# A change to a kernel

A Trainium2 kernel in Tile. Each change is traced through the code before it is run; then its result is given, and at the end why.

## The inputs

From the reference program:

~~~python
D_MODEL = 1024
BATCH = 1
SEQ = 1024
DEPTH = 1
D_A = 1024
N_HEADS = 4
HEAD_DIM = D_A // N_HEADS
QK_CONV = 4
CHUNK = 64
D_B = 1024
DW_K = 31
EPS = 1e-6
SPLIT_SIZES = (D_A, D_A, D_A, D_A, N_HEADS, N_HEADS, D_A,
               2 * D_B, D_B,
               D_MODEL, D_MODEL)
N_PROJ = int(sum(SPLIT_SIZES))
SPLIT_POINTS = tuple(int(s) for s in np.cumsum(SPLIT_SIZES)[:-1])
kernel_name = "hybrid_mlstm_conformer_conv_gated_merge"
_first_inputs = setup_inputs
_narrow_inputs = setup_inputs
_drawn_inputs = setup_inputs
def setup_inputs(seed: int = 0) -> dict:
    key = jax.random.key(seed)
    ks = jax.random.split(key, 16)
    L = DEPTH
    nrm = lambda k, shape, scale: jax.random.normal(k, shape, jnp.float32) * scale
    f_bias = jnp.tile(jnp.linspace(3.0, 6.0, N_HEADS, dtype=jnp.float32), (L, 1))
    b_if = jnp.concatenate([nrm(ks[3], (L, N_HEADS), 0.1),
                            f_bias + nrm(ks[4], (L, N_HEADS), 0.1)], axis=-1)
    return {
        "x": nrm(ks[0], (BATCH, SEQ, D_MODEL), 1.0),
        "norm_g": 1.0 + nrm(ks[1], (L, D_MODEL), 0.02),
        "w_in": nrm(ks[2], (L, D_MODEL, N_PROJ), D_MODEL ** -0.5),
        "b_if": b_if,
        "conv_qk_w": nrm(ks[5], (L, QK_CONV, 2 * D_A), QK_CONV ** -0.5),
        "conv_qk_b": nrm(ks[6], (L, 2 * D_A), 0.02),
        "mhn_g": 1.0 + nrm(ks[7], (L, D_A), 0.02),
        "dw_w": nrm(ks[8], (L, DW_K, D_B), DW_K ** -0.5),
        "dw_b": nrm(ks[9], (L, D_B), 0.02),
        "ln_g": 1.0 + nrm(ks[10], (L, D_B), 0.02),
        "ln_b": nrm(ks[11], (L, D_B), 0.02),
        "w_pa": nrm(ks[12], (L, D_A, D_MODEL), D_A ** -0.5),
        "w_pb": nrm(ks[13], (L, D_B, D_MODEL), D_B ** -0.5),
        "w_out": nrm(ks[14], (L, D_MODEL, D_MODEL), D_MODEL ** -0.5),
        "final_g": 1.0 + nrm(ks[15], (D_MODEL,), 0.02),
    }
def setup_inputs(seed=0):
    import zlib
    import numpy as np
    out = dict(_first_inputs(seed))
    spreads = {}
    factors = {'norm_g': 5.851,
     'conv_qk_b': 200.0,
     'mhn_g': 140.405,
     'dw_b': 7.698,
     'ln_g': 133.176,
     'ln_b': 126.552,
     'final_g': 23.367}
    for name, (base, spread) in spreads.items():
        noise = np.random.default_rng([zlib.crc32(name.encode()), seed]).standard_normal(out[name].shape)
        drawn = base * np.exp(spread * noise) if base else spread * noise
        out[name] = __import__('jax').numpy.asarray(drawn.astype(out[name].dtype))
    for name, factor in factors.items():
        out[name] = (out[name] * factor).astype(out[name].dtype)
    return out
def setup_inputs(seed=0):
    out = dict(_narrow_inputs(seed))
    wider = {'mhn_g': 4.65, 'ln_g': 4.65, 'ln_b': 4.67, 'final_g': 3.21}
    for name, times in wider.items():
        mean = out[name].mean()
        out[name] = (mean + times * (out[name] - mean)).astype(out[name].dtype)
    return out
def setup_inputs(seed=0):
    import zlib
    import numpy as np
    out = dict(_drawn_inputs(seed))
    spreads = {}
    factors = {}
    for name, (base, spread) in spreads.items():
        noise = np.random.default_rng([zlib.crc32(name.encode()), seed]).standard_normal(out[name].shape)
        drawn = base * np.exp(spread * noise) if base else spread * noise
        out[name] = __import__('jax').numpy.asarray(drawn.astype(out[name].dtype))
    for name, factor in factors.items():
        out[name] = (out[name] * factor).astype(out[name].dtype)
    return out
~~~

## The kernel

This version passes the check below.

~~~python
from contextlib import ExitStack, nullcontext
from itertools import chain, islice
import concourse.bass as bass
import concourse.tile as tile
from concourse import mybir
from concourse.masks import make_identity
from concourse._compat import with_exitstack
F32 = mybir.dt.float32
F32R = mybir.dt.float32r
AF = mybir.ActivationFunctionType
ALU = mybir.AluOpType
PSUM = bass.MemoryType.PSUM
DRAM = bass.MemoryType.DRAM
P = 128
S = 1024
D = 1024
KT = D // P
TT = S // P
H = 4
DH = 256
CS = 256
NC = S // CS
KQ = 4
KD = 31
EPS = 1e-6
BIG = 1e30
PASSES = ((0, 0), (0, 1), (1, 0))
LATER = 1200
VW = DH + 2
VN = DH + 2 * H
Q0, K0, V0, O0, IF0, ZA0, GA0_, GB0_, ZB0, MA0, MB0 = (
    0, 1024, 2048, 3072, 4096, 4104, 5128, 6152, 7176, 8200, 9224)
DMA_LOW = "tsb"
ORDER = ("q0 mb0 k0 ma0 gb1 ga1 q1 o0 za0 k1 mb1 gb2 ga2 ma1 q2 o1 za1 k2 gb3 ga3 mb2 q3 o2 za2 k3 ma2 "
         "zb0 zb1 zb2 zb3 o3 za3 mb3 ma3")
LN_AT = 27
@with_exitstack
def kernel_body(ctx: ExitStack, tc: tile.TileContext, x, norm_g, w_in, b_if, conv_qk_w, conv_qk_b,
                      mhn_g, dw_w, dw_b, ln_g, ln_b, w_pa, w_pb, w_out, final_g, out):
    nc = tc.nc
    x, out = x[0], out[0]
    w_in, w_pa, w_pb, w_out = w_in[0], w_pa[0], w_pb[0], w_out[0]
    def pool(name, bufs=1, **kw):
        cm = tc.tile_pool(name=name, bufs=bufs, **kw)
        return cm, cm.__enter__()
    def close(cm):
        cm.__exit__(None, None, None)
    cpool = ctx.enter_context(tc.tile_pool(name="cpool", bufs=1))
    dpool = ctx.enter_context(tc.tile_pool(name="dpool", bufs=1, space=DRAM))
    ms_cm, ms_pool = pool("ms_pool", bufs=4, space=PSUM)
    pj_cm, pj_pool = pool("pj_pool", bufs=2, space=PSUM)
    state = {"pj": pj_pool, "ms": ms_pool, "tail": None}
    def pj(name):
        return state["pj"].tile([P, S], F32, tag="pj", name=name)
    def ms(name, shape=None):
        return state["ms"].tile(shape or [P, 512], F32, tag="ms", name=name)
    dram = lambda name, shape: dpool.tile(shape, F32, name=name)
    c_dram, q_dram, k_dram, g_dram, u_dram, oa_dram, sga_dram, sgb_dram, m1_dram, z_dram = (
        dram(n, [KT, P, S]) for n in ("c_dram", "q_dram", "k_dram", "g_dram", "u_dram", "oa_dram", "sga_dram", "sgb_dram", "m1_dram", "z_dram"))
    v_dram = dram("v_dram", [H, S, DH])
    s1_dram = dram("s1_dram", [P, S])
    r_dram = dram("r_dram", [H, S])
    ac_dram = dram("ac_dram", [H, NC])
    mu_dram = dram("mu_dram", [2, TT, P])
    ident = cpool.tile([P, P], F32, name="ident")
    make_identity(nc, ident)
    ones = cpool.tile([P, 2], F32, name="ones")
    nc.gpsimd.memset(ones, 1.0)
    half = cpool.tile([P, TT], F32, name="half")
    nc.gpsimd.memset(half, -0.5)
    bif = cpool.tile([H, 2], F32, name="bif")
    par = cpool.tile([P, 112], F32, name="par")
    dww = cpool.tile([P, 2 * 124], F32, name="dww")
    cols = cpool.tile([P, TT, 4, H], F32, name="cols")
    acb = cpool.tile([P, H, NC], F32, name="acb")
    cw = lambda k, t: par[:, k * 16 + t:k * 16 + t + 1]
    cb = lambda t: par[:, 64 + t:65 + t]
    mg = lambda t: par[:, 80 + t:81 + t]
    db = lambda t: par[:, 88 + t:89 + t]
    lg = lambda t: par[:, 96 + t:97 + t]
    lb = lambda t: par[:, 104 + t:105 + t]
    dw = lambda k, t: dww[:, k * KT + t:k * KT + t + 1]
    def split(hi, lo, src):
        ins = nc.scalar.copy(hi, src)
        nc.vector.tensor_tensor(lo, src, hi.bitcast(F32), op=ALU.subtract)
        return ins
    def mm3(ps, pairs, first=True, last=True, lo_last=False):
        todo = [(a[p], b[q]) for a, b in pairs for p, q in PASSES]
        if lo_last:
            todo = [(a[p], b[q]) for p, q in PASSES for a, b in pairs]
        for j, (a, b) in enumerate(todo):
            nc.tensor.matmul(ps, a, b, start=(first and j == 0), stop=(last and j == len(todo) - 1))
    hb_cm, hb_pool = pool("hb_pool", side="right", reuse_waits="tile")
    hb = hb_pool.tile([P, 4, 2, 4, 512], F32R, name="hb")
    wq_cm, wq = pool("wq", side="right", reuse_waits="tile")
    def hpair(k, sl):
        hf, a = divmod(sl.start, 512)
        b = a + sl.stop - sl.start
        blk = 2 * hf + k // 4
        return hb[:, blk, 0, k % 4, a:b], hb[:, blk, 1, k % 4, a:b]
    jobs = []
    def load_v(n, l):
        h, r = jobs[n]["h"], jobs[n]["rawv"]
        rows = slice(l * 4 * P, (l + 1) * 4 * P)
        nc.sync.dma_start(r[:, l, :, 0:DH],
                          w_in[rows, V0 + h * DH:V0 + (h + 1) * DH].rearrange("(k p) c -> p k c", p=P))
        if h == 0:
            nc.sync.dma_start(r[:, l, :, DH:VN],
                              w_in[rows, IF0:IF0 + 2 * H].rearrange("(k p) c -> p k c", p=P))
    def load(n):
        if n < len(jobs) and "raw" not in jobs[n]:
            j = jobs[n]
            if n == 0:
                raw = state["st"].tile([P, 8 * VN], F32, name="raw0")
            else:
                raw = wq.tile([P, 4 * 512], F32, tag="raw", name=f"raw{n}", bufs=2)
            j["raw"] = raw
            if j["kind"] == "v":
                j["nv"] = VN if n == 0 else DH
                j["rawv"] = raw.rearrange("p (l k c) -> p l k c", l=2, k=4)
                if n:
                    load_v(n, 0)
                    load_v(n, 1)
            else:
                r = raw.rearrange("p (b k c) -> p b k c", b=4, k=4)
                j["rawb"] = raw.rearrange("p (b n) -> p b n", b=4)
                for b, (t, l) in enumerate(((1, 0), (0, 0), (0, 1), (1, 1))):
                    c0 = j["c"][t]
                    nc.sync.dma_start(r[:, b, :, :], w_in[l * 4 * P:(l + 1) * 4 * P, c0:c0 + P].rearrange(
                        "(k p) c -> p k c", p=P))
    def halves(n, tag):
        return [wq.tile([P, 2 * 512], F32R, tag=x, name=f"{x}{n}{tag}", bufs=4) for x in ("hi", "lo")]
    def prep_v(n, l):
        j = jobs[n]
        load(n)
        two = halves(n, l) if n else [state["st"].tile([P, 4 * VN], F32R, name=f"{x}0_{l}") for x in ("hi", "lo")]
        hi, lo = [t.rearrange("p (k c) -> p k c", k=4) for t in two]
        split(hi, lo, j["rawv"][:, l])
        j[l] = (hi, lo)
    def prep(n):
        if n >= len(jobs):
            return
        j = jobs[n]
        if j["kind"] == "v":
            for l in range(2):
                prep_v(n, l)
                yield
            return
        raw = j["rawb"]
        def pair(tag, src):
            nb = src.shape[1]
            hi, lo = [t[:, 0:nb * 512].rearrange("p (b n) -> p b n", b=nb) for t in halves(n, tag)]
            if tag in DMA_LOW and not j["plain"]:
                nc.scalar.copy(hi, src)
                nc.scalar.activation(lo, hi.bitcast(F32), AF.Copy, scale=-1.0)
                nc.gpsimd.dma_start(lo, src, accum_op=ALU.add)
            else:
                split(hi, lo, src)
            return [tuple(t[:, b].rearrange("p (k c) -> p k c", k=4) for t in (hi, lo)) for b in range(nb)]
        if j["plain"]:
            a21, a11 = pair("a", raw[:, 0:2])
            yield
            a12, a22 = pair("b", raw[:, 2:4])
            j["w"] = ((a11, a12), (a21, a22))
            return
        yield
        a11, a12 = pair("a", raw[:, 1:3])
        sm = [wq.tile([P, 2, 512], F32, tag="sum", name=f"sum{n}_{i}", bufs=2) for i in range(2)]
        nc.vector.tensor_tensor(sm[0][:, 0], raw[:, 0], raw[:, 3], op=ALU.add)
        nc.vector.tensor_tensor(sm[0][:, 1], sm[0][:, 0], raw[:, 1], op=ALU.add)
        yield
        s1, s2 = pair("t", sm[0])
        nc.vector.tensor_tensor(sm[1][:, 0], raw[:, 0], raw[:, 1], op=ALU.add)
        nc.vector.tensor_tensor(sm[1][:, 1], sm[0][:, 1], raw[:, 2], op=ALU.add)
        yield
        s3, s4 = pair("s", sm[1])
        yield
        (a22,) = pair("b", raw[:, 3:4])
        j["w"] = (a11, a12, s1, s2, s3, s4, a22)
    def startup(st_pool):
        gr = st_pool.tile([1, D], F32, name="gr")
        one_row = st_pool.tile([1, P], F32, name="one_row")
        nc.gpsimd.memset(one_row, 1.0)
        xts, evac, scaled = {}, {}, {}
        after = lambda ins: tc.issue_after(ins.ins) if ins is not None else nullcontext()
        def load_x(t):
            if t < TT:
                xts[t] = st_pool.tile([P, D], F32, tag="xt", name=f"xt{t}", bufs=4)
                nc.sync.dma_start(xts[t], x[t * P:(t + 1) * P, :])
        load_x(0)
        nc.sync.dma_start(gr, norm_g[0:1, :])
        load(0)
        load_v(0, 0)
        load_x(1)
        load_v(0, 1)
        load_x(2)
        ng = [ms("ng0"), ms("ng1")]
        for hf in range(2):
            nc.tensor.matmul(ng[hf], one_row, gr[:, hf * 512:(hf + 1) * 512], start=True, stop=True)
        for t in range(TT):
            load_x(t + 3)
            xt = xts.pop(t)
            sq = st_pool.tile([P, D], F32, tag="sq", name=f"sq{t}")
            ss = st_pool.tile([P, 1], F32, tag="ss", name=f"ss{t}", bufs=2)
            with after(evac.get(t - 2)):
                nc.scalar.activation(sq, xt, AF.Square, accum_out=ss)
            rs = st_pool.tile([P, 1], F32, tag="rs", name=f"rs{t}", bufs=2)
            with after(scaled.get(t - 1)):
                nc.vector.tensor_scalar(rs, ss, 1.0 / D, EPS, op0=ALU.mult, op1=ALU.add)
            nc.gpsimd.tensor_tensor(rs, rs, half[:, 0:1], op=ALU.pow)
            hn = st_pool.tile([P, D], F32, tag="hn", name=f"hn{t}", bufs=2)
            for hf in range(2):
                hs = slice(hf * 512, (hf + 1) * 512)
                scaled[t] = nc.vector.scalar_tensor_tensor(hn[:, hs], xt[:, hs], rs, ng[hf], op0=ALU.mult, op1=ALU.mult)
            ps = pj(f"xT{t}")
            for k in range(KT):
                nc.tensor.transpose(ps[:, k * P:(k + 1) * P], hn[:, k * P:(k + 1) * P], ident)
            if t < 2:
                with after(scaled[t]):
                    prep_v(0, t)
            hv = hb[:, 2 * (t // 4):2 * (t // 4) + 2, :, :, (t % 4) * P:(t % 4 + 1) * P]
            psv = ps.rearrange("p (l k c) -> p l k c", l=2, k=4)
            evac[t] = split(hv[:, :, 0], hv[:, :, 1], psv)
            yield
    def load_params(st_pool):
        ra = st_pool.tile([112, P], F32, name="ra")
        nc.sync.dma_start(ra[0:64, :], conv_qk_w[0].rearrange("k (t p) -> (k t) p", p=P))
        for r0, n, src in ((64, 16, conv_qk_b), (80, 8, mhn_g), (88, 8, dw_b), (96, 8, ln_g), (104, 8, ln_b)):
            nc.sync.dma_start(ra[r0:r0 + n, :], src[0].rearrange("(t p) -> t p", p=P))
        nc.sync.dma_start(bif, b_if[0].rearrange("(j h) -> h j", h=H))
        rd = st_pool.tile([124, 2, P], F32, name="rd")
        dsrc = dw_w[0].rearrange("k (t p) -> (k t) p", p=P)
        for j in range(2):
            nc.sync.dma_start(rd[:, j, :], dsrc[j * 124:(j + 1) * 124, :])
        ps = ms("par_ps")
        nc.tensor.transpose(ps[:, 0:112], ra, ident[0:112, 0:112])
        for j in range(2):
            nc.tensor.transpose(ps[:, 112 + j * 124:112 + (j + 1) * 124], rd[:, j, :], ident[0:124, 0:124])
        nc.vector.tensor_copy(par, ps[:, 0:112])
        nc.vector.tensor_copy(dww, ps[:, 112:360])
    ift = cpool.tile([P, TT, 2 * H], F32, name="ift")
    def v_job(n, h):
        j = jobs[n]
        nv = DH if h else VN
        v_rows = v_dram[h].rearrange("(g t p) c -> g p t c", g=2, p=P)
        def wpair(k):
            hi, lo = j[k // 4]
            return hi[:, k % 4, :], lo[:, k % 4, :]
        if h == 0:
            for t in range(TT):
                if t:
                    state["start"](t + 1)
                if t % 4 == 0:
                    vt = state["st"].tile([P, 4, DH], F32, tag="vt", name=f"vt0_{t}", bufs=2)
                ps = ms(f"v0_{t}")
                sl = slice(t * P, (t + 1) * P)
                mm3(ps[:, 0:nv], [(hpair(k, sl), wpair(k)) for k in range(KT)], lo_last=t < 2)
                nc.scalar.copy(vt[:, t % 4, :], ps[:, 0:DH])
                nc.vector.tensor_copy(ift[:, t, :], ps[:, DH:nv])
                if t % 4 == 3:
                    nc.sync.dma_start(v_rows[t // 4], vt)
                yield
            return
        for g in ((1, 0) if h == H - 1 else (0, 1)):
            vt = state["tmp"].tile([P, 4, DH], F32, tag="tmp", name=f"vt{h}_{g}", bufs=5)
            for i in range(4):
                t = g * 4 + i
                if i % 2 == 0:
                    ps = state["qb"].tile([P, 2, DH], F32, tag="qb", name=f"v{h}_{t}")
                mm3(ps[:, i % 2, :], [(hpair(k, slice(t * P, (t + 1) * P)), wpair(k)) for k in range(KT)])
                yield
                if i % 2:
                    nc.scalar.copy(vt[:, i - 1:i + 1, :], ps)
            nc.sync.dma_start(v_rows[g], vt)
    def gates():
        g_cm, gp = pool("gp", reuse_waits="tile")
        row = lambda n: gp.tile([H, S], F32, name=n)
        ir, fr, ab, e, u, w = (row(n) for n in ("ir", "fr", "ab", "er", "ur", "wr"))
        st = gp.tile([P, S], F32, name="gst")
        nc.gpsimd.memset(st, 0.0)
        on = gp.tile([H, NC, CS], F32, name="onr")
        nc.gpsimd.memset(on, 1.0)
        nc.gpsimd.memset(on[:, :, 0:1], 0.0)
        for j, dst in ((0, ir), (1, fr)):
            for hf in range(2):
                ps = ms(f"ifT{j}{hf}")
                for t in range(4):
                    nc.tensor.transpose(ps[0:H, t * P:(t + 1) * P], ift[:, hf * 4 + t, j * H:(j + 1) * H], ident)
                nc.scalar.activation(dst[:, hf * 512:(hf + 1) * 512], ps[0:H, :], AF.Identity, bias=bif[:, j:j + 1])
        nc.scalar.activation(ab, fr, AF.Abs)
        nc.scalar.activation(e, ab, AF.Exp, scale=-1.0)
        nc.vector.tensor_scalar(u, e, 1.0, None, op0=ALU.add)
        nc.scalar.activation(ab, u, AF.Ln)
        nc.vector.tensor_scalar(w, u, -1.0, None, op0=ALU.add)
        nc.vector.tensor_tensor(w, e, w, op=ALU.subtract)
        nc.vector.reciprocal(u, u)
        nc.vector.tensor_tensor(w, w, u, op=ALU.mult)
        nc.vector.tensor_tensor(ab, ab, w, op=ALU.add)
        lf = fr
        nc.vector.scalar_tensor_tensor(lf, fr, 0.0, ab, op0=ALU.min, op1=ALU.subtract)
        m, b = ab, w
        nc.vector.tensor_tensor_scan(m, lf, ir, 0.0, op0=ALU.add, op1=ALU.max)
        nc.vector.tensor_tensor_scan(b, on.rearrange("p c s -> p (c s)"), lf, 0.0, op0=ALU.mult, op1=ALU.add)
        R = e
        nc.vector.tensor_tensor(R, b, m, op=ALU.subtract)
        nc.sync.dma_start(r_dram, R)
        C = u
        nc.vector.tensor_tensor(C, ir, b, op=ALU.subtract)
        nc.vector.tensor_copy(st[0:H, :], C)
        for c in range(NC):
            sl = slice(c * CS, (c + 1) * CS)
            if c:
                nc.scalar.activation(st[32:32 + H, sl], R[:, sl], AF.Exp, bias=m[:, c * CS - 1:c * CS])
            if c < NC - 1:
                nc.scalar.activation(st[64:64 + H, sl], C[:, sl], AF.Exp, bias=R[:, (c + 1) * CS - 1:(c + 1) * CS])
        nc.scalar.activation(st[96:96 + H, :], m, AF.Exp, scale=-1.0)
        yield
        for hf in range(2):
            ps = ms(f"gT{hf}")
            for t in range(4):
                nc.tensor.transpose(ps[:, t * P:(t + 1) * P], st[:, (hf * 4 + t) * P:(hf * 4 + t + 1) * P], ident)
            nc.vector.tensor_copy(cols[:, hf * 4:hf * 4 + 4],
                                  ps.rearrange("p (t q y) -> p t q y", t=4, q=4)[:, :, :, 0:H])
        ac = gp.tile([H, NC], F32, name="ac_s")
        nc.vector.tensor_copy(ac, st[32:32 + H, :].rearrange("p (c s) -> p c s", c=NC)[:, :, CS - 1:CS].rearrange(
            "p c s -> p (c s)"))
        nc.sync.dma_start(ac_dram, ac)
        nc.sync.dma_start(acb.rearrange("p h c -> p (h c)"),
                          ac_dram.rearrange("h c -> (h c)").unsqueeze(0).broadcast_to([P, H * NC]))
        close(g_cm)
    def sums(ext):
        later = []
        for k in range(4):
            r = wq.tile([P, 4 * 512], F32, tag="raw", name=f"tr{k}", bufs=2).rearrange("p (b n) -> p b n", b=4)
            nc.vector.tensor_tensor(r, hb[:, :, 0, k, :].bitcast(F32), hb[:, :, 1, k, :].bitcast(F32), op=ALU.add)
            if k % 2 == 0:
                t1 = wq.tile([P, 2, 512], F32, tag="sum", name=f"t1_{k}", bufs=2)
                later.append(t1)
            u = t1[:, k % 2]
            t3 = wq.tile([P, 4 * 512], F32, tag="raw", name=f"t3_{k}", bufs=2).rearrange("p (b n) -> p b n", b=4)[:, 0:3]
            nc.vector.tensor_tensor(u, r[:, 0], r[:, 2], op=ALU.subtract)
            nc.vector.tensor_tensor(t3[:, 0], r[:, 3], r[:, 2], op=ALU.subtract)
            nc.vector.scalar_tensor_tensor(t3[:, 1], u, -1.0, r[:, 3], op0=ALU.mult, op1=ALU.subtract)
            nc.vector.scalar_tensor_tensor(t3[:, 2], t3[:, 1], -1.0, r[:, 1], op0=ALU.mult, op1=ALU.subtract)
            split(ext[:, :, 0, k, :], ext[:, :, 1, k, :], t3)
            yield
        for k in (0, 2):
            split(hb[:, 2, 0, k:k + 2, :], hb[:, 2, 1, k:k + 2, :], later[k // 2])
        yield
    def product(ps, a, b, first, last):
        for k in range(4):
            for p, q in PASSES:
                nc.tensor.matmul(ps, a[p][:, k, :], b[:, q, k, :], start=(first and k == 0 and p == 0 and q == 0),
                                 stop=(k == 3 and p == 1), skip_group_check=True)
    def quad(n, dst, emit):
        j = jobs[n]
        bank = lambda name: state["qb"].tile([P, 512], F32, tag="qb", name=f"{name}{n}")
        if j["plain"]:
            for t in range(2):
                for hf in range(2):
                    ps = bank(f"c{t}{hf}")
                    for l in range(2):
                        product(ps, j["w"][t][l], hb[:, 2 * hf + l], l == 0, l == 1)
                        yield
                    emit(t, hf, ps, False)
            return
        ext = state["ext"]
        b11, b21, t1, b22 = (hb[:, i] for i in range(4))
        t3, t2, t4 = (ext[:, i] for i in range(3))
        a11, a12, s1, s2, s3, s4, a22 = j["w"]
        X, Z = bank("x"), bank("z")
        product(X, a11, b11, True, False)
        yield
        if state["tail"]:
            state["tail"]()
        nc.scalar.copy(dst(0, 0), X)
        product(Z, s1, t1, True, False)
        yield
        nc.scalar.copy(dst(1, 1), Z)
        product(X, s2, t2, False, False)
        yield
        nc.scalar.copy(dst(0, 1), X)
        W = bank("w")
        product(W, a12, b21, True, True)
        yield
        nc.vector.tensor_tensor(dst(0, 0), W, dst(0, 0), op=ALU.add)
        emit(0, 0, dst(0, 0), False)
        product(X, s3, t3, False, False)
        yield
        nc.vector.scalar_tensor_tensor(dst(1, 1), X, -1.0, dst(1, 1), op0=ALU.mult, op1=ALU.subtract)
        emit(1, 1, dst(1, 1), False)
        product(Z, s4, b22, False, True)
        yield
        nc.vector.tensor_tensor(dst(0, 1), Z, dst(0, 1), op=ALU.add)
        emit(0, 1, dst(0, 1), False)
        def tail():
            product(X, a22, t4, False, True)
            emit(1, 0, X, True)
        state["tail"] = tail
    HF = (slice(0, 512), slice(512, 1024))
    sgn = lambda neg: -1.0 if neg else 1.0
    def pairs_of(tags, n, bufs=5):
        return [state["tmp"].tile([P, S], F32, tag="tmp", name=f"{tags}{n}_{t}", bufs=bufs) for t in range(2)]
    def act_job(n, func, store=None, keep=None, by=None):
        t = pairs_of("f", n)
        seen = [0, 0]
        def emit(j, hf, src, neg):
            nc.scalar.activation(t[j][:, HF[hf]], src, func, scale=sgn(neg))
            seen[j] += 1
            if seen[j] == 2:
                if by:
                    b = by(j)
                    nc.vector.tensor_tensor(t[j], t[j], b, op=ALU.mult)
                if store:
                    (nc.sync if by else nc.scalar).dma_start(store(j), t[j])
        if keep:
            state[keep] = t
        return quad(n, lambda j, hf: t[j][:, HF[hf]], emit)
    def qk_job(n, h, which):
        raw = pairs_of("qr", n)
        acc = pairs_of("qa", n)
        seen = [0, 0]
        def conv(j):
            t = which * 8 + h * 2 + j
            nc.scalar.activation(acc[j], raw[j], AF.Identity, bias=cb(t), scale=cw(KQ - 1, t))
            for s in range(1, KQ):
                nc.vector.scalar_tensor_tensor(acc[j][:, s:], raw[j][:, 0:S - s], cw(KQ - 1 - s, t), acc[j][:, s:],
                                               op0=ALU.mult, op1=ALU.add)
            nc.scalar.activation(acc[j], acc[j], AF.Silu)
            nc.scalar.dma_start((q_dram, k_dram)[which][2 * h + j], acc[j])
        dst = lambda j, hf: raw[j][:, HF[hf]]
        def emit(j, hf, src, neg):
            if neg:
                nc.scalar.activation(dst(j, hf), src, AF.Copy, scale=sgn(neg))
            seen[j] += 1
            if seen[j] == 2:
                conv(j)
        return quad(n, dst, emit)
    def glu_job(n, c0):
        cv = state["cv"]
        us = []
        for j in range(2):
            u = cv.tile([P, KD - 1 + S], F32, tag="u", name=f"u{c0 + j}", bufs=2)
            nc.gpsimd.memset(u[:, 0:KD - 1], 0.0)
            us.append(u)
        seen = [0, 0]
        dst = lambda j, hf: us[j][:, KD - 1 + hf * 512:KD - 1 + (hf + 1) * 512]
        def conv(c, u):
            acc = cv.tile([P, S], F32, tag="acc", name=f"acc{c}", bufs=1)
            with tc.high_priority(offset=-LATER):
                nc.vector.tensor_scalar(acc, u[:, 0:S], dw(0, c), db(c), op0=ALU.mult, op1=ALU.add)
                for k in range(1, KD):
                    nc.vector.scalar_tensor_tensor(acc, u[:, k:k + S], dw(k, c), acc, op0=ALU.mult, op1=ALU.add)
                nc.sync.dma_start(c_dram[c], acc)
                if c == 0:
                    nc.sync.dma_start(s1_dram, acc)
                else:
                    nc.gpsimd.dma_start(s1_dram, acc, accum_op=ALU.add)
        def emit(j, hf, src, neg):
            sg = state["sg"][j][:, HF[hf]]
            if neg:
                nc.vector.scalar_tensor_tensor(dst(j, hf), src, -1.0, sg, op0=ALU.mult, op1=ALU.mult)
            else:
                nc.vector.tensor_tensor(dst(j, hf), src, sg, op=ALU.mult)
            seen[j] += 1
            if seen[j] == 2:
                conv(c0 + j, us[j])
        return quad(n, dst, emit)
    def add(name, fn, base, i, plain=False):
        n = len(jobs)
        jobs.append(dict(kind="q", name=name, c=(base + 2 * i * P, base + (2 * i + 1) * P),
                         plain=plain, fn=fn))
        return n
    def add_v(h):
        jobs.append(dict(kind="v", h=h, name="v", fn=lambda n: v_job(n, h)))
    kinds = dict(
        q=(Q0, lambda i: lambda n: qk_job(n, i, 0)),
        k=(K0, lambda i: lambda n: qk_job(n, i, 1)),
        o=(O0, lambda i: lambda n: act_job(n, AF.Sigmoid, keep="gate")),
        za=(ZA0, lambda i: lambda n: act_job(n, AF.Silu, store=lambda j: g_dram[2 * i + j],
                                             by=lambda j: state["gate"][j])),
        gb=(GB0_, lambda i: lambda n: act_job(n, AF.Sigmoid, keep="sg")),
        ga=(GA0_, lambda i: lambda n: glu_job(n, 2 * i)),
        mb=(MB0, lambda i: lambda n: act_job(n, AF.Sigmoid, store=lambda j: sgb_dram[2 * i + j])),
        ma=(MA0, lambda i: lambda n: act_job(n, AF.Sigmoid, store=lambda j: sga_dram[2 * i + j])),
        zb=(ZB0, lambda i: lambda n: act_job(n, AF.Silu, store=lambda j: z_dram[2 * i + j])))
    def add_q(name):
        base, fn = kinds[name[:-1]]
        i = int(name[-1])
        add(name, fn(i), base, i, plain=name in ("gb0", "ga0"))
    add_v(0)
    add_q("gb0")
    add_q("ga0")
    for h in range(1, H):
        add_v(h)
    for name in ORDER.split():
        add_q(name)
    def token_stat(acc, n):
        ps = ms(f"tstat{n}")
        for t in range(TT):
            nc.tensor.matmul(ps[:, 2 * t:2 * t + 2], acc[:, t * P:(t + 1) * P], ones, start=True, stop=True)
        st = lns.tile([P, TT], F32, name=f"tst{n}")
        return ps[:, 0:2 * TT].rearrange("p (t o) -> p t o", o=2)[:, :, 0:1].rearrange("p t o -> p (t o)"), st
    def to_row(st, n, dst):
        ps = ms(f"trow{n}")
        nc.tensor.transpose(ps[0:TT, 0:P], st, ident)
        rw = lns.tile([TT, P], F32, tag="rw", name=f"rw{n}", bufs=1)
        nc.vector.tensor_copy(rw, ps[0:TT, 0:P])
        nc.sync.dma_start(mu_dram[n], rw)
        nc.sync.dma_start(dst, mu_dram[n].rearrange("t p -> (t p)").unsqueeze(0).broadcast_to([P, S]))
    def load_c(c, n):
        if c >= KT:
            return None, None
        ct = state["cv"].tile([P, KD - 1 + S], F32, tag="u", name=f"ct{n}_{c}", bufs=2)[:, 0:S]
        nc.sync.dma_start(ct, c_dram[c])
        z = None
        if n:
            z = state["tmp"].tile([P, S], F32, tag="tmp", name=f"z{c}", bufs=5)
            nc.sync.dma_start(z, z_dram[c])
        return ct, z
    def layer_norm():
        sv = lns.tile([P, S], F32, name="sv")
        s1 = state["cv"].tile([P, KD - 1 + S], F32, tag="u", name="s1", bufs=2)[:, 0:S]
        nc.sync.dma_start(s1, s1_dram)
        yield
        ps, st = token_stat(s1, 0)
        nc.vector.tensor_scalar(st, ps, 1.0 / D, None, op0=ALU.mult)
        yield
        mu = state["cv"].tile([P, S], F32, tag="acc", name="mu", bufs=1)
        to_row(st, 0, mu)
        yield
        yield
        ahead = load_c(0, 0)
        for c in range(KT):
            ct = ahead[0]
            ahead = load_c(c + 1, 0)
            nc.vector.tensor_tensor(ct, ct, mu, op=ALU.subtract)
            if c == 0:
                nc.scalar.activation(sv, ct, AF.Square)
            else:
                nc.scalar.activation(ct, ct, AF.Square)
                nc.vector.tensor_tensor(sv, sv, ct, op=ALU.add)
            yield
        yield
        ps, st = token_stat(sv, 1)
        nc.vector.tensor_scalar(st, ps, 1.0 / D, EPS, op0=ALU.mult, op1=ALU.add)
        nc.gpsimd.tensor_tensor(st, st, half, op=ALU.pow)
        yield
        to_row(st, 1, sv)
        yield
        ahead = load_c(0, 1)
        for c in range(KT):
            ct, z = ahead
            ahead = load_c(c + 1, 1)
            nc.vector.tensor_tensor(ct, ct, mu, op=ALU.subtract)
            nc.vector.tensor_tensor(ct, ct, sv, op=ALU.mult)
            nc.scalar.activation(ct, ct, AF.Silu, bias=lb(c), scale=lg(c))
            nc.vector.tensor_tensor(z, z, ct, op=ALU.mult)
            nc.sync.dma_start(u_dram[c], z)
            yield
    def run_job(n, *others):
        load(n + 1)
        side = [prep(n + 1) if n + 1 < len(jobs) else iter(()), *others]
        for step, _ in enumerate(jobs[n]["fn"](n)):
            if step > 1:
                for g in side:
                    next(g, None)
        for _ in side[0]:
            pass
    st_cm, st_pool = pool("st_pool", reuse_waits="tile")
    warm = ms("warm")
    for _ in range(11):
        nc.tensor.transpose(warm[:, 0:P], ident, ident)
    state["st"] = st_pool
    gen = startup(st_pool)
    def start(t):
        next(gen, None)
        if t == 4:
            load_params(st_pool)
    state["start"] = start
    start(0)
    start(1)
    run_job(0)
    close(st_cm)
    close(pj_cm)
    close(ms_cm)
    ms_cm, state["ms"] = pool("ms2_pool", bufs=2, space=PSUM)
    qb_cm, state["qb"] = pool("qb", bufs=6, space=PSUM)
    lns_cm, lns = pool("lns", reuse_waits="tile")
    tmp_cm, state["tmp"] = pool("tmp", reuse_waits="tile")
    cv_cm, state["cv"] = pool("cv", reuse_waits="tile")
    gate_steps = gates()
    next(gate_steps)
    run_job(1)
    next(gate_steps, None)
    ext_cm, ext_pool = pool("ext_pool", reuse_waits="tile")
    state["ext"] = ext_pool.tile([P, 3, 2, 4, 512], F32R, name="ext")
    run_job(2)
    tsums = sums(state["ext"])
    run_job(3, islice(tsums, 4))
    run_job(4)
    run_job(5, chain([0] * 2, tsums))
    ln = layer_norm()
    for n in range(6, len(jobs)):
        run_job(n, *([ln] if n >= 6 + LN_AT else []))
    state["tail"]()
    for _ in ln:
        pass
    close(ext_cm)
    close(cv_cm)
    close(tmp_cm)
    close(lns_cm)
    close(qb_cm)
    close(ms_cm)
    close(wq_cm)
    close(hb_cm)
    ms_cm, state["ms"] = pool("ms3_pool", bufs=4, space=PSUM)
    pj_cm, state["pj"] = pool("pj2_pool", bufs=2, space=PSUM)
    wp_cm, wpool = pool("wpool", reuse_waits="tile")
    yp_cm, yp = pool("yp", reuse_waits="tile")
    u2_cm, u2p = pool("u2p", side="right", reuse_waits="tile")
    mp_cms, (mpt, mpm, mpa, mp) = zip(*[pool(n, side="right", reuse_waits="tile") for n in ("mpt", "mpm", "mpa", "mp")])
    mask = mp.tile([P, CS], F32, name="mask")
    nc.gpsimd.memset(mask, BIG)
    nc.gpsimd.affine_select(mask, mask, pattern=[[1, CS]], compare_op=ALU.is_ge, fill=-BIG, base=0,
                            channel_multiplier=-1)
    def w_cm(w, c0):
        return lambda raw: nc.sync.dma_start(raw.rearrange("p (k c) -> p k c", k=KT),
                                             w[:, c0:c0 + P].rearrange("(k p) c -> p k c", p=P))
    def w_half(w, c0, j):
        return lambda raw: nc.sync.dma_start(raw.rearrange("p (k c) -> p k c", k=4),
                                             w[j * 4 * P:(j + 1) * 4 * P, c0:c0 + DH].rearrange("(k p) c -> p k c", p=P))
    slots = [w_cm(w_pb, d * P) for d in range(KT)] + [w_cm(w_pa, d * P) for d in range(KT)]
    slots += [w_half(w_out, n * DH, j) for n in range(D // DH) for j in range(2)]
    raws, splits, done = {}, {}, set()
    def do_load(i):
        if i < len(slots) and i not in raws and i not in done:
            raws[i] = wpool.tile([P, KT * P], F32, tag="wr", name=f"wr{i}", bufs=2)
            slots[i](raws[i])
    def do_split(i):
        if i < len(slots) and i not in done:
            do_load(i)
            done.add(i)
            hi, lo = [wpool.tile([P, KT * P], F32R, tag=x, name=f"{x}{i}", bufs=3) for x in ("whi", "wlo")]
            split(hi, lo, raws.pop(i))
            splits[i] = (hi, lo)
    def ahead(i, n):
        for j in range(i, i + n + 1):
            do_split(j)
        do_load(i + n + 1)
    def proj(i, name, rhs):
        do_split(i)
        wv = [v.rearrange("p (k c) -> p k c", k=KT) for v in splits.pop(i)]
        ps = pj(name)
        for hf in range(2):
            sl = slice(hf * 512, (hf + 1) * 512)
            pairs = [((wv[0][:, k, :], wv[1][:, k, :]), rhs(k, sl)) for k in range(KT)]
            for k in range(0, KT, 2):
                mm3(ps[:, sl], pairs[k:k + 2], first=k == 0, last=k == KT - 2)
                yield
        return ps
    def mlstm(h, c):
        sl = slice(c * CS, (c + 1) * CS)
        t0 = 2 * c
        n = f"{h}_{c}"
        L = {}
        col = lambda qn, j: cols[:, t0 + j, qn, h:h + 1]
        sides = lambda name: state.setdefault((name, h), None)
        def loads():
            rb = mpa.tile([P, CS], F32, tag="rb", name=f"rb{n}", bufs=2)
            nc.sync.dma_start(rb, r_dram[h:h + 1, sl].broadcast_to([P, CS]))
            q, k, v = [mpa.tile([P, 2, CS], F32, tag=x, name=f"{x}{n}", bufs=2) for x in "qkv"]
            for dst, src in ((q, q_dram), (k, k_dram)):
                nc.sync.dma_start(dst, src[2 * h:2 * h + 2, :, sl].rearrange("d p s -> p d s"))
            nc.sync.dma_start(v, v_dram[h, sl, :].rearrange("(j p) e -> p j e", p=P))
            L.update(rb=rb, q=q, k=k, v=v)
        def prepare():
            rb, q, k, v = (L[x] for x in ("rb", "q", "k", "v"))
            qh, ql, kh, kl = [mpt.tile([P, 2, CS], F32R, tag=x, name=f"{x}{n}", bufs=2) for x in ("qh", "ql", "kh", "kl")]
            nc.scalar.activation(qh, q, AF.Copy, scale=DH ** -0.5)
            nc.vector.scalar_tensor_tensor(ql, q, DH ** -0.5, qh.bitcast(F32), op0=ALU.mult, op1=ALU.subtract)
            split(kh, kl, k)
            dm = mpm.tile([P, 3 * P], F32, tag="dm", name=f"dm{n}", bufs=2)
            nc.vector.scalar_tensor_tensor(dm[:, 0:CS], rb, col(0, 0), mask, op0=ALU.add, op1=ALU.min)
            nc.vector.scalar_tensor_tensor(dm[:, CS:], rb[:, P:], col(0, 1), mask[:, 0:P], op0=ALU.add, op1=ALU.min)
            nc.scalar.activation(dm, dm, AF.Exp)
            vh, vl = [mpm.tile([P, 2, VW], F32R, tag=x, name=f"{x}{n}", bufs=2) for x in ("vh", "vl")]
            split(vh[:, :, 0:DH], vl[:, :, 0:DH], v)
            nc.gpsimd.memset(vh[:, :, DH:DH + 1].bitcast(F32), 1.0)
            nc.gpsimd.memset(vh[:, :, DH + 1:VW].bitcast(F32), 0.0)
            nc.gpsimd.memset(vl[:, :, DH:VW].bitcast(F32), 0.0)
            L.update(qh=qh, ql=ql, kh=kh, kl=kl, dm=dm, vh=vh, vl=vl)
        def scores():
            qh, ql, kh, kl, dm = (L[x] for x in ("qh", "ql", "kh", "kl", "dm"))
            sc = ms(f"sc{n}")
            for (a, b), ks, qs in (((0, CS), slice(0, P), slice(0, CS)), ((CS, 3 * P), slice(P, CS), slice(P, CS))):
                mm3(sc[:, a:b], [((kh[:, d, ks], kl[:, d, ks]), (qh[:, d, qs], ql[:, d, qs])) for d in range(2)])
            nc.vector.tensor_tensor(dm, sc[:, 0:3 * P], dm, op=ALU.mult)
            ph, pl = [mpm.tile([P, 3 * P], F32R, tag=x, name=f"{x}{n}", bufs=2) for x in ("ph", "pl")]
            split(ph, pl, dm)
            L.update(ph=ph, pl=pl, inter=[])
        def inter():
            qh, ql = L["qh"], L["ql"]
            for j in range(2 if c else 0):
                tsl = slice(j * P, (j + 1) * P)
                cs = state["C", h]
                ip = ms(f"ip{n}_{j}")
                mm3(ip[:, 0:VW], [((qh[:, d, tsl], ql[:, d, tsl]), (cs[1][:, d, :], cs[2][:, d, :]))
                                  for d in range(2)])
                it = mpm.tile([P, VW], F32, tag="inter", name=f"inter{n}_{j}", bufs=4)
                nc.scalar.activation(it, ip[:, 0:VW], AF.Copy, scale=col(1, j))
                L["inter"].append(it)
        def keys():
            if c == NC - 1:
                return
            k = L["k"]
            kwh = mpm.tile([P, 2, DH], F32R, tag="kwh", name=f"kwh{n}")
            kwl = mpm.tile([P, 2, DH], F32R, tag="kwl", name=f"kwl{n}")
            for j in range(2):
                tp = ms(f"kt{n}_{j}")
                for d in range(2):
                    nc.tensor.transpose(tp[:, d * P:(d + 1) * P], k[:, d, j * P:(j + 1) * P], ident)
                nc.scalar.activation(kwh[:, j, :], tp[:, 0:DH], AF.Copy, scale=col(2, j))
                nc.vector.scalar_tensor_tensor(kwl[:, j, :], tp[:, 0:DH], col(2, j), kwh[:, j, :].bitcast(F32),
                                               op0=ALU.mult, op1=ALU.subtract)
            L.update(kwh=kwh, kwl=kwl)
        def values():
            ph, pl, vh, vl = (L[x] for x in ("ph", "pl", "vh", "vl"))
            num = mp.tile([P, 2, VW], F32, tag="num", name=f"num{n}", bufs=2)
            L["num"] = num
            for j in range(2):
                np_ = ms(f"np{n}_{j}")
                bl = [(slice(0, P), 0)] if j == 0 else [(slice(P, CS), 0), (slice(CS, 3 * P), 1)]
                mm3(np_[:, 0:VW], [((ph[:, b], pl[:, b]), (vh[:, sj, :], vl[:, sj, :])) for b, sj in bl])
                if c:
                    nc.vector.tensor_tensor(num[:, j, :], np_[:, 0:VW], L["inter"][j], op=ALU.add)
                else:
                    nc.scalar.copy(num[:, j, :], np_[:, 0:VW])
        def update():
            if c < NC - 1:
                kwh, kwl, vh, vl = (L[x] for x in ("kwh", "kwl", "vh", "vl"))
                a = h % 2
                if c:
                    cf, ch, cl = state["C", h]
                else:
                    cf = mp.tile([P, 2, VW], F32, tag=f"cf{a}", name=f"cf{h}")
                    ch = mp.tile([P, 2, VW], F32R, tag=f"ch{a}", name=f"ch{h}")
                    cl = mp.tile([P, 2, VW], F32R, tag=f"cl{a}", name=f"cl{h}")
                for d in range(2):
                    up = ms(f"up{n}_{d}")
                    ds_ = slice(d * P, (d + 1) * P)
                    mm3(up[:, 0:VW], [((kwh[:, j, ds_], kwl[:, j, ds_]), (vh[:, j, :], vl[:, j, :]))
                                      for j in range(2)])
                    if c:
                        nc.vector.scalar_tensor_tensor(cf[:, d, :], cf[:, d, :], acb[:, h, c:c + 1], up[:, 0:VW],
                                                       op0=ALU.mult, op1=ALU.add)
                    else:
                        nc.scalar.copy(cf[:, d, :], up[:, 0:VW])
                split(ch, cl, cf)
                state["C", h] = (cf, ch, cl)
            num = L["num"]
            r = mp.tile([P, 2], F32, tag="r", name=f"r{n}", bufs=2)
            den = num[:, :, DH:DH + 1].rearrange("p j o -> p (j o)")
            nc.vector.scalar_tensor_tensor(r, den, -1.0, den, op0=ALU.mult, op1=ALU.max)
            nc.vector.tensor_tensor(r, r, cols[:, t0:t0 + 2, 3, h:h + 1].rearrange("p j o -> p (j o)"), op=ALU.max)
            nc.vector.reciprocal(r, r)
            ss = mp.tile([P, 2], F32, tag="ssm", name=f"ssm{n}", bufs=2)
            nrm = mp.tile([P, 2, DH], F32, tag="nrm", name=f"nrm{n}", bufs=2)
            for j in range(2):
                nc.scalar.activation(nrm[:, j, :], num[:, j, 0:DH], AF.Square, scale=r[:, j:j + 1],
                                     accum_out=ss[:, j:j + 1])
            nc.gpsimd.tensor_scalar(ss, ss, 1.0 / DH, EPS, op0=ALU.mult, op1=ALU.add)
            nc.gpsimd.tensor_tensor(ss, ss, half[:, 0:2], op=ALU.pow)
            nc.gpsimd.tensor_tensor(ss, ss, r, op=ALU.mult)
            for j in range(2):
                nc.vector.tensor_scalar(nrm[:, j, :], num[:, j, 0:DH], ss[:, j:j + 1], None, op0=ALU.mult)
            L["nrm"] = nrm
            gate = mp.tile([P, 2, CS], F32, tag="gate", name=f"gate{n}", bufs=2)
            nc.sync.dma_start(gate, g_dram[2 * h:2 * h + 2, :, sl].rearrange("d p s -> p d s"))
            L["gate"] = gate
        def finish():
            nrm, gate = L["nrm"], L["gate"]
            op = ms(f"op{n}")
            for d in range(2):
                for j in range(2):
                    nc.tensor.transpose(op[:, d * CS + j * P:d * CS + (j + 1) * P], nrm[:, j, d * P:(d + 1) * P], ident)
            for d in range(2):
                nc.vector.scalar_tensor_tensor(gate[:, d, :], op[:, d * CS:(d + 1) * CS], mg(h * 2 + d),
                                               gate[:, d, :], op0=ALU.mult, op1=ALU.mult)
            nc.gpsimd.dma_start(oa_dram[h * 2:h * 2 + 2, :, sl].rearrange("d p s -> p d s"), gate)
        return dict(l=loads, p=prepare, s=scores, i=inter, k=keys, v=values, u=update, f=finish)
    chunks = [mlstm(h, c) for g in (0, 2) for c in range(NC) for h in (g, g + 1)]
    def stages():
        at = lambda i, s: chunks[i][s] if 0 <= i < len(chunks) else None
        for i in range(len(chunks) + 1):
            for f in (at(i - 1, "v"), at(i - 1, "u"), at(i + 2, "l"), at(i, "s"), None, at(i, "k"), at(i + 1, "p"), None,
                      at(i - 2, "f"), None, at(i, "i")):
                yield f
        yield chunks[-1]["f"]
    u2 = []
    def u2_tile(c):
        ut = u2p.tile([P, 2, S], F32R, tag="u2", name=f"u2_{c}", bufs=KT)
        raw = yp.tile([P, S], F32, tag="st", name=f"ur{c}", bufs=2)
        nc.sync.dma_start(raw, u_dram[c])
        split(ut[:, 0, :], ut[:, 1, :], raw)
        u2.append(ut)
    m1 = [None] * KT
    def y_b():
        for d in range(KT):
            sg = yp.tile([P, S], F32, tag="st", name=f"sgb{d}", bufs=2)
            nc.sync.dma_start(sg, sgb_dram[d])
            ps = yield from proj(d, f"yb{d}", rhs=lambda k, sl: (u2[k][:, 0, sl], u2[k][:, 1, sl]))
            if state.get("oap"):
                m1[d] = state["oap"].tile([P, S], F32, name=f"m1k{d}")
                nc.vector.tensor_tensor(m1[d], ps, sg, op=ALU.mult)
            else:
                nc.vector.tensor_tensor(sg, ps, sg, op=ALU.mult)
                nc.gpsimd.dma_start(m1_dram[d], sg)
    chunks[0]["l"]()
    chunks[1]["l"]()
    do_load(0)
    chunks[0]["p"]()
    yb = y_b()
    ny = 0
    last = False
    for i, f in enumerate(stages()):
        if f is not None:
            f()
        elif i > 22:
            for _ in range(1 if ny % 8 else 1):
                next(yb, None)
                if ny % 8 == 0:
                    ahead(ny // 8, 1)
                ny += 1
        if 2 <= i < 2 + KT:
            u2_tile(i - 2)
        if i == 12:
            do_split(0)
    for cm in mp_cms[::-1]:
        close(cm)
    oa_cm, oap = pool("oap", side="right", reuse_waits="tile")
    state["oap"] = oap
    oa = [oap.tile([P, 2, S], F32R, name=f"oa{d}") for d in range(KT - 1, -1, -1)][::-1]
    def oa_tile(d):
        raw = oap.tile([P, S], F32, tag="oar", name=f"oar{d}", bufs=2)
        nc.sync.dma_start(raw, oa_dram[d])
        split(oa[d][:, 0, :], oa[d][:, 1, :], raw)
    todo = list(range(KT))
    for _ in range(3):
        oa_tile(todo.pop(0))
    for _ in yb:
        if ny % 8 == 0:
            ahead(ny // 8, 1)
        ny += 1
        if todo:
            oa_tile(todo.pop(0))
    while todo:
        oa_tile(todo.pop(0))
    def run(gen, i):
        while True:
            try:
                next(gen)
            except StopIteration as e:
                return e.value
            ahead(i, 1)
    mrg = []
    p_o = 2 * KT
    for d in range(KT):
        i = KT + d
        sg = yp.tile([P, S], F32, tag="st", name=f"sga{d}", bufs=2)
        nc.sync.dma_start(sg, sga_dram[d])
        if m1[d] is None:
            m1[d] = yp.tile([P, S], F32, tag="m1", name=f"m1_{d}", bufs=2)
            nc.sync.dma_start(m1[d], m1_dram[d])
        ps = run(proj(i, f"ya{d}", rhs=lambda k, sl: (oa[k][:, 0, sl], oa[k][:, 1, sl])), i)
        mt = u2p.tile([P, 2, S], F32R, tag="u2", name=f"mrg{d}", bufs=KT)
        for hf in range(2):
            sl = slice(hf * 512, (hf + 1) * 512)
            nc.vector.tensor_tensor(sg[:, sl], ps[:, sl], sg[:, sl], op=ALU.mult)
            nc.vector.tensor_tensor(sg[:, sl], sg[:, sl], m1[d][:, sl], op=ALU.add)
            split(mt[:, 0, sl], mt[:, 1, sl], sg[:, sl])
        mrg.append(mt)
    close(oa_cm)
    r_cm, rp = pool("rp", side="right", reuse_waits="tile")
    res = rp.tile([P, TT, D], F32, name="res")
    for t in range(TT):
        nc.sync.dma_start(res[:, t, :], x[t * P:(t + 1) * P, :])
    fg = yp.tile([P, S], F32, tag="st", name="fg", bufs=2)
    nc.sync.dma_start(fg, final_g.unsqueeze(0).broadcast_to([P, D]))
    junk = rp.tile([P, DH], F32, name="junk")
    ss = rp.tile([P, TT, 4], F32, name="fss")
    rs = rp.tile([P, TT], F32, name="frs")
    for n in range(4):
        i = p_o + 2 * n
        w2 = []
        for j in range(2):
            do_split(i + j)
            w2.append([v.rearrange("p (k c) -> p k c", k=4) for v in splits.pop(i + j)])
        sl = slice(n * DH, (n + 1) * DH)
        def mm(ps, t, k0, k1):
            tsl = slice(t * P, (t + 1) * P)
            mm3(ps[:, 0:DH], [((mrg[k][:, 0, tsl], mrg[k][:, 1, tsl]), (w2[k // 4][0][:, k % 4, :], w2[k // 4][1][:, k % 4, :]))
                              for k in range(k0, k1)], first=k0 == 0, last=k1 == KT)
        pss = {}
        if n == 0:
            for t in range(4):
                pss[t] = ms(f"out{n}_{t}")
                mm(pss[t], t, 0, KT - 1)
        for t in range(TT):
            if t in pss:
                ps = pss[t]
                mm(ps, t, KT - 1, KT)
            else:
                ps = ms(f"out{n}_{t}")
                mm(ps, t, 0, KT)
            if t == 0:
                ahead(i, 2)
            r = res[:, t, sl]
            nc.vector.tensor_tensor(r, ps[:, 0:DH], r, op=ALU.add)
            nc.scalar.activation(junk, r, AF.Square, accum_out=ss[:, t, n:n + 1])
            nc.vector.tensor_tensor(r, r, fg[:, sl], op=ALU.mult)
            if n == 2:
                nc.vector.tensor_reduce(rs[:, t:t + 1], ss[:, t, 0:3], axis=mybir.AxisListType.X, op=ALU.add)
                nc.vector.tensor_scalar(rs[:, t:t + 1], rs[:, t:t + 1], 1.0 / D, EPS, op0=ALU.mult, op1=ALU.add)
            if n == 3:
                st = rs[:, t:t + 1]
                nc.gpsimd.tensor_scalar(st, ss[:, t, 3:4], 1.0 / D, st, op0=ALU.mult, op1=ALU.add)
                nc.gpsimd.tensor_tensor(st, st, half[:, 0:1], op=ALU.pow)
                cut = 384 if t == TT - 1 else D
                nc.scalar.activation(res[:, t, 0:cut], res[:, t, 0:cut], AF.Copy, scale=st)
                if cut < D:
                    nc.vector.tensor_scalar(res[:, t, cut:D], res[:, t, cut:D], st, None, op0=ALU.mult)
                nc.sync.dma_start(out[t * P:(t + 1) * P, :], res[:, t, :])
    close(r_cm)
    close(u2_cm)
    close(yp_cm)
    close(wp_cm)
    close(pj_cm)
    close(ms_cm)
_INS = ['x', 'norm_g', 'w_in', 'b_if', 'conv_qk_w', 'conv_qk_b', 'mhn_g', 'dw_w', 'dw_b', 'ln_g', 'ln_b',
        'w_pa', 'w_pb', 'w_out', 'final_g']
_OUTS = [((1, 1024, 1024), 'float32')]
def kernel(**inputs):
    import numpy as _np
    import concourse.bacc as _bacc
    import concourse.tile as _tile
    from concourse import mybir as _mybir
    from concourse.bass_utils import run_bass_kernel_spmd as _run
    nc = _bacc.Bacc("TRN2", target_bir_lowering=False, num_devices=1)
    arrays, args = {}, []
    for name in _INS:
        a = _np.ascontiguousarray(inputs[name])
        arrays[f"in_{name}_dram"] = a
        args.append(nc.dram_tensor(f"in_{name}_dram", a.shape, _mybir.dt.from_np(a.dtype), kind="ExternalInput").ap())
    for i, (shape, dtype) in enumerate(_OUTS):
        dt = _mybir.dt.from_np(_np.dtype(dtype))
        args.append(nc.dram_tensor(f"out_{i}_dram", shape, dt, kind="ExternalOutput").ap())
    with _tile.TileContext(nc) as tc:
        kernel_body(tc, *args)
    r = _run(nc, [arrays], core_ids=[0])
    got = tuple(r.results[0][f"out_{i}_dram"] for i in range(len(_OUTS)))
    return got[0]
~~~

## The check

Each version is built for the chip and then run in the instruction-level simulator with its race detector on. The run must end, and the outputs must be finite and agree with the reference within bounds. A version can fail by a data race, a semaphore race, a deadlock, NaN or inf, wrong values, a read of memory that it has not written, or a refusal by the build. The simulator fills memory that was never written with NaN and refuses most reads of bytes that still belong to an earlier tile. Tile gives a tile its slot at its first write; tiles of one tag take their slots in the order in which the code first writes them, while other ready work may be reordered; a deadlock over slots is found when the kernel is built.

## Change 1, to the kernel above

~~~diff
--- before.py
+++ after.py
@@ -31,9 +31,9 @@
 Q0, K0, V0, O0, IF0, ZA0, GA0_, GB0_, ZB0, MA0, MB0 = (
     0, 1024, 2048, 3072, 4096, 4104, 5128, 6152, 7176, 8200, 9224)
 DMA_LOW = "tsb"
-ORDER = ("q0 mb0 k0 ma0 gb1 ga1 q1 o0 za0 k1 mb1 gb2 ga2 ma1 q2 o1 za1 k2 gb3 ga3 mb2 q3 o2 za2 k3 ma2 "
-         "zb0 zb1 zb2 zb3 o3 za3 mb3 ma3")
-LN_AT = 27
+ORDER = ("q0 gb1 ga1 mb0 k0 ma0 q1 mb1 gb2 ga2 k1 o0 za0 q2 ma1 gb3 ga3 k2 mb2 q3 o1 za1 k3 ma2 "
+         "zb0 zb1 zb2 zb3 o2 za2 o3 za3 mb3 ma3")
+LN_AT = 26
 @with_exitstack
 def kernel_body(ctx: ExitStack, tc: tile.TileContext, x, norm_g, w_in, b_if, conv_qk_w, conv_qk_b,
                       mhn_g, dw_w, dw_b, ln_g, ln_b, w_pa, w_pb, w_out, final_g, out):
@@ -438,6 +438,7 @@
         return quad(n, dst, emit)
     def glu_job(n, c0):
         cv = state["cv"]
+        sgs = state["sg"]
         us = []
         for j in range(2):
             u = cv.tile([P, KD - 1 + S], F32, tag="u", name=f"u{c0 + j}", bufs=2)
@@ -457,7 +458,7 @@
                 else:
                     nc.gpsimd.dma_start(s1_dram, acc, accum_op=ALU.add)
         def emit(j, hf, src, neg):
-            sg = state["sg"][j][:, HF[hf]]
+            sg = sgs[j][:, HF[hf]]
             if neg:
                 nc.vector.scalar_tensor_tensor(dst(j, hf), src, -1.0, sg, op0=ALU.mult, op1=ALU.mult)
             else:
@@ -478,7 +479,7 @@
         k=(K0, lambda i: lambda n: qk_job(n, i, 1)),
         o=(O0, lambda i: lambda n: act_job(n, AF.Sigmoid, keep="gate")),
         za=(ZA0, lambda i: lambda n: act_job(n, AF.Silu, store=lambda j: g_dram[2 * i + j],
-                                             by=lambda j: state["gate"][j])),
+                                             by=state["gate"].__getitem__)),
         gb=(GB0_, lambda i: lambda n: act_job(n, AF.Sigmoid, keep="sg")),
         ga=(GA0_, lambda i: lambda n: glu_job(n, 2 * i)),
         mb=(MB0, lambda i: lambda n: act_job(n, AF.Sigmoid, store=lambda j: sgb_dram[2 * i + j])),
~~~

### Trace

1. Diff by hunk.
   - `ORDER` and `LN_AT`: the 34 quad jobs after index 5 are permuted, and the layer norm joins at list index 26 instead of 27. Touched: tag `tmp` (5 slots), `u` (2), `acc` (1), `qb` (6 banks), DRAM `z_dram`, `s1_dram`, `g_dram`.
   - `glu_job`: `sgs = state["sg"]` is taken at job start.
   - `emit` in `glu_job` reads `sgs[j]`.
   - `za`: `by` becomes `state["gate"].__getitem__`.

2. Is the list complete? New order: q0 gb1 ga1 mb0 k0 ma0 q1 mb1 gb2 ga2 (10), k1 o0 za0 q2 ma1 gb3 ga3 k2 mb2 q3 (20), o1 za1 k3 ma2 (24), zb0..zb3 (28), o2 za2 o3 za3 mb3 ma3 (34). Every q, k, o, za, mb, ma, zb has indices 0..3, and gb, ga have 1..3; gb0 and ga0 are added separately. No output buffer loses its writer.

3. When is `state["gate"]` evaluated? It stands inside `lambda n: act_job(...)`, called by `jobs[n]["fn"](n)`, not when `kinds` is built. Each o job directly precedes its za and runs `state[keep] = t`. The key exists, and `if by:` sees a bound method, which is true.

4. The tail is where binding matters. `quad` stores `tail`, and the next job runs it between its first and second product. For za2 that next job is o3, whose `act_job` has already set `state["gate"]` to o3's tiles. A late read would take the wrong gate. The bound `__getitem__` belongs to o2's list, so half (1,0) of za2 multiplies by o2's tile. The o2 tail writes that tile inside za2, before za2's own tail. Values stay right.

5. `sgs`: gb1/ga1, gb2/ga2 and gb3/ga3 are adjacent, and gb0 precedes ga0. `glu_job` is an ordinary function, so the read happens after the gb job installed its list. The gb tail fills half (1,0) within ga, ahead of the ga tail's use.

6. Does the layer norm read `z_dram` before it is traced as written? `quad` yields 6 times; `step > 1` gives 4 advances per job. From zb2: advances 1-4, zb3 5-8, o2 9-12, za2 13-16, o3 17-20, za3 21-24. Yields before the second pass: 1 + 1 + 2 + 8 + 1 + 1 + 1 = 15, so advance 16 loads z0 and z1, and advance 22 loads z7. The zb3 tail storing `z_dram[7]` is traced early in o2. Advance 1 reads `s1_dram`; the last conv, from ga3's tail, is traced in k2, long before.

7. Can `tmp` lock? At advance 16, in za2, o2's two tiles and za2's two tiles are held; z0 is the fifth and z1 would be a sixth. z1 must wait. The release of z0 needs the subtraction of `mu`, the multiply by `sv`, Silu, the product and the `u_dram[0]` store, none of which needs z1 or another `tmp` slot. Its store follows z1's load on sync in the code, but ready work may be placed before a load that has no slot. Then o3's tiles follow; za2's tail, traced before them, frees o2's pair. At advance 21, o3's pair, za3's pair and z5 fill five and z6 waits for z5, which is likewise independent. No cycle.

8. Elsewhere on `tmp`: q0 uses two raw and two acc tiles, then gb1 needs two; the convolution of q0 frees its own without gb1. gb1's pair stays until ga1's tail, beside mb0's pair: four. k3 after za1 needs four, with za1's tail traced first.

9. `u` and `acc`: ga1 now comes two jobs after v3, so its memset of `u` may wait for the delayed conv(0) and conv(1). Those need `acc`, `c_dram` and the `s1_dram` accumulate only; none reads ga1's tiles. They are lower in priority, not dependent on later work. ga1 to ga2 and ga2 to ga3 remain 7 jobs apart. The accumulates still come c=0 first, in ascending c. The Trainium skill's DMA page warns that an accumulate loses a write landing between its read and write; same-tensor dependencies with completion waits keep these apart, on unchanged lines.

10. Does the norm finish? Eight jobs give 32 advances against about 24 needed, and `for _ in ln` drains any rest. Weight preparation depends on job kind and `plain`, whose names gb0 and ga0 are unchanged; no new operand or shape appears.

11. Forecast: a pass. The riskiest new access is za2's deferred gate multiply inside o3, closed by the list bound in `by=state["gate"].__getitem__`; next is z1's wait for a `tmp` slot, closed by z0's independent release.

Verdict before the run: it passes the check (chance of passing: 88 in 100).

### Result

The version passed the check. It also gave the right result on a Trainium2 chip.

## Why change 1 passed

A near version read memory that it had not written, or went out of bounds:

~~~text
RuntimeError: Attempt to read data for sbuf tensor f36_1_5959 (id: 568) accessed memory that's potentially conflicting with
  - f35_0_5796 (line 403, id: 548)
~~~

From that version to this one:

~~~diff
--- before.py
+++ after.py
@@ -439,4 +439,5 @@
     def glu_job(n, c0):
         cv = state["cv"]
+        sgs = state["sg"]
         us = []
         for j in range(2):
@@ -458,5 +459,5 @@
                     nc.gpsimd.dma_start(s1_dram, acc, accum_op=ALU.add)
         def emit(j, hf, src, neg):
-            sg = state["sg"][j][:, HF[hf]]
+            sg = sgs[j][:, HF[hf]]
             if neg:
                 nc.vector.scalar_tensor_tensor(dst(j, hf), src, -1.0, sg, op0=ALU.mult, op1=ALU.mult)
@@ -479,5 +480,5 @@
         o=(O0, lambda i: lambda n: act_job(n, AF.Sigmoid, keep="gate")),
         za=(ZA0, lambda i: lambda n: act_job(n, AF.Silu, store=lambda j: g_dram[2 * i + j],
-                                             by=lambda j: state["gate"][j])),
+                                             by=state["gate"].__getitem__)),
         gb=(GB0_, lambda i: lambda n: act_job(n, AF.Sigmoid, keep="sg")),
         ga=(GA0_, lambda i: lambda n: glu_job(n, 2 * i)),
~~~

`quad` leaves the last product of a job in `state["tail"]`, and the next job runs it after its own first product. In the new `ORDER`, `o2 za2 o3 za3` puts o3 (job 36) right behind za2 (job 35). `act_job` for o3 sets `state[keep] = t` when it is called, before za2's tail runs.

That tail calls `emit(1, 0, X, True)`, which brings `seen[1]` to 2 and calls `by(1)`. With `by=lambda j: state["gate"][j]` it gets o3's tile `f36_1`, whose first write, `nc.scalar.copy(dst(1, 1), Z)`, comes later in the code. The near version's message names a read of `f36_1` in conflict with `f35_0`, a tile of za2. Likely `f36_1`, still unwritten, was placed on memory that `f35_0` held.

`by=state["gate"].__getitem__` is evaluated when za2's job starts and binds o2's list. Half (1,0) of o2's tile 1 is written by o2's tail inside za2, so it is complete before za2's tail reads it. The old order never put an o job behind a za job: za0, za1, za2 and za3 were followed by k1, k2, k3 and mb3, so the late lookup was safe there. The rule comes from the code, and the message confirms it.

The `sgs` binding changes nothing in this order, since mb0, k1 and k2 follow ga1, ga2 and ga3.

The trace in hindsight. Step 4 decided it: it found the late lookup in za2's tail inside o3 and the list that closes it; step 3 set out when the lookup is evaluated.

One step is false. Step 9 says "ga1 now comes two jobs after v3"; v3 is job 5, q0 6, gb1 7 and ga1 8, so ga1 is the third job after v3, and the conclusion does not depend on it.

Step 7 rests on how the scheduler places the `z1` load, a guess about the builder. The run settles that no cycle over the `tmp` slots arises; it equally settles the doubts over `u` and `acc` in step 9.

To carry over. When jobs that hand a deferred tail to the next job are reordered, check for each tail which shared dictionary entries it looks up late, and whether the job now following replaces them first.
